# A change to a kernel

A Trainium2 kernel in raw Bass. Each change is traced through the code before it is run; then its result is given, and at the end why.

## The inputs

From the reference program:

~~~python
D_MODEL = 1024
BATCH = 1
SEQ = 128
DEPTH = 1
DEC_BATCH = 1
DEC_SEQ = 512
PAST_LEN = 128
GRID_W = 64
ROPE_BASE = 10000.0
EPS = 1e-6
NEG_INF = -1e30
Q_BLOCK = 128
A_HEADS = 4
A_HEAD_DIM = 64
A_V_DIM = 2 * A_HEAD_DIM
A_WIDTH = A_HEADS * A_V_DIM
B_HEADS = 8
B_KV_HEADS = 2
B_GROUP = B_HEADS // B_KV_HEADS
B_HEAD_DIM = 64
B_WIDTH = B_HEADS * B_HEAD_DIM
WINDOW = 128
QA_COLS = A_HEADS * 2 * A_HEAD_DIM
KA_COLS = A_HEADS * 2 * A_HEAD_DIM
VA_COLS = A_WIDTH
QB_COLS = B_WIDTH
KB_COLS = B_KV_HEADS * B_HEAD_DIM
VB_COLS = B_KV_HEADS * B_HEAD_DIM
GATE_COLS = 2 * D_MODEL
IN_COLS = QA_COLS + KA_COLS + VA_COLS + QB_COLS + KB_COLS + VB_COLS + GATE_COLS
N_GROUPS = 4
EXPERTS_PER_GROUP = 8
N_EXPERTS = N_GROUPS * EXPERTS_PER_GROUP
TOP_K = 2
D_EXPERT = 512
MOE_BLOCK = 128
kernel_name = "hybrid_diffattn_swa_hmoe_dit_step"
_drawn_inputs = setup_inputs
def setup_inputs(seed: int = 0) -> dict:
    key = jax.random.key(seed)
    ks = iter(jax.random.split(key, 40))
    f = jnp.float32
    def nrm(shape, scale=1.0):
        return jax.random.normal(next(ks), shape, f) * scale
    def gain(shape):
        return 1.0 + nrm(shape, 0.05)
    D = D_MODEL
    return {
        'x_prompt': nrm((BATCH, SEQ, D)),
        'x_sample': nrm((DEC_BATCH, DEC_SEQ, D)),
        'c': nrm((DEC_BATCH, D)),
        'cache_diff_k': nrm((DEC_BATCH, DEPTH, PAST_LEN, A_HEADS, 2, A_HEAD_DIM)),
        'cache_diff_v': nrm((DEC_BATCH, DEPTH, PAST_LEN, A_HEADS, A_V_DIM)),
        'cache_swa_k': nrm((DEC_BATCH, DEPTH, PAST_LEN, B_KV_HEADS, B_HEAD_DIM)),
        'cache_swa_v': nrm((DEC_BATCH, DEPTH, PAST_LEN, B_KV_HEADS, B_HEAD_DIM)),
        'c_ctx': nrm((D,)),
        'w_ada': nrm((DEPTH, D, 6 * D), 0.5 * D ** -0.5),
        'b_ada': nrm((DEPTH, 6 * D), 0.01),
        'g_pre_mix': gain((DEPTH, D)),
        'g_post_mix': gain((DEPTH, D)),
        'g_pre_ffn': gain((DEPTH, D)),
        'g_post_ffn': gain((DEPTH, D)),
        'w_in': nrm((DEPTH, D, IN_COLS), D ** -0.5),
        'lam_q1': nrm((DEPTH, A_HEAD_DIM), 0.1),
        'lam_k1': nrm((DEPTH, A_HEAD_DIM), 0.1),
        'lam_q2': nrm((DEPTH, A_HEAD_DIM), 0.1),
        'lam_k2': nrm((DEPTH, A_HEAD_DIM), 0.1),
        'g_diff_head': gain((DEPTH, A_V_DIM)),
        'sink': nrm((DEPTH, B_HEADS), 0.5),
        'w_proj_a': nrm((DEPTH, A_WIDTH, D), A_WIDTH ** -0.5),
        'w_proj_b': nrm((DEPTH, B_WIDTH, D), B_WIDTH ** -0.5),
        'w_out': nrm((DEPTH, D, D), D ** -0.5),
        'w_router_group': nrm((DEPTH, D, N_GROUPS), D ** -0.5),
        'b_router_group': nrm((DEPTH, N_GROUPS), 0.01),
        'w_router_expert': nrm((DEPTH, D, N_EXPERTS), D ** -0.5),
        'b_router_expert': nrm((DEPTH, N_EXPERTS), 0.01),
        'w_e1': nrm((DEPTH, N_EXPERTS, D, D_EXPERT), D ** -0.5),
        'w_e3': nrm((DEPTH, N_EXPERTS, D, D_EXPERT), D ** -0.5),
        'w_e2': nrm((DEPTH, N_EXPERTS, D_EXPERT, D), D_EXPERT ** -0.5),
    }
def setup_inputs(seed=0):
    import zlib
    import numpy as np
    out = dict(_drawn_inputs(seed))
    spreads = {}
    factors = {'g_post_ffn': 3.918, 'lam_k2': 2.694, 'sink': 8.0, 'b_router_expert': 3.017}
    for name, (base, spread) in spreads.items():
        noise = np.random.default_rng([zlib.crc32(name.encode()), seed]).standard_normal(out[name].shape)
        drawn = base * np.exp(spread * noise) if base else spread * noise
        out[name] = __import__('jax').numpy.asarray(drawn.astype(out[name].dtype))
    for name, factor in factors.items():
        out[name] = (out[name] * factor).astype(out[name].dtype)
    return out
~~~

## The kernel

This version passes the check below. Parts that the changes do not touch are left out, as marked.

~~~python
from contextlib import ExitStack
import numpy as np
import concourse.bass as bass
from concourse import mybir
ALU = mybir.AluOpType
ACT = mybir.ActivationFunctionType
F32 = mybir.dt.float32
F32R = mybir.dt.float32r
BF16 = mybir.dt.bfloat16
I32 = mybir.dt.int32
U32 = mybir.dt.uint32
AX = mybir.AxisListType
P = 128
D = 1024
KD = D // P
# ... lines 16 to 19 left out
AH, HD, AV = 4, 64, 128
BH, BKV, BG = 8, 2, 4
# ... lines 22 to 30 left out
SCALE = HD ** -0.5
# ... lines 32 to 44 left out
    for i, (kind, _, _) in enumerate(units):
# ... lines 46 to 49 left out
def attention_steps():
    steps = [("diff", 0, h, [(0, 1)], 1, [1], 0) for h in range(AH)]
# ... lines 52 to 62 left out
def build(nc, t):
# ... lines 64 to 66 left out
    steps = attention_steps()
    NSTEP = len(steps)
    NDIFF = AH * NT
    NOUT = 2 * NT
    last_step = {q: max(i for i, s in enumerate(steps) if s[6] == q) for q in range(NOUT)}
    with ExitStack() as ctx:
        def sem(name):
            return ctx.enter_context(nc.semaphore(name))
        base = (nc.sbuf_base + 31) // 32 * 32
        place = [base]
        def at(name, cols, dt=F32, offset=None):
# ... lines 78 to 109 left out
        pt = at("pt", 2 * 8 * P)
        ident = at("ident", P)
# ... lines 112 to 124 left out
        stat = at("stat", 64)
# ... lines 126 to 128 left out
        gh = at("gh", 1)
# ... lines 130 to 136 left out
        orow = at("orow", 512)
        osq_base = place[0]
        osq = at("osq", 512)
# ... lines 140 to 163 left out
        of = rows[:, 3840:3840 + 512]
# ... lines 165 to 168 left out
        ah = act_hi[:, :].rearrange("p (k n) -> p k n", k=KD)
        al = act_lo[:, :].rearrange("p (k n) -> p k n", k=KD)
# ... lines 171 to 185 left out
        def rb(name, cols, dt=F32):
# ... lines 187 to 204 left out
        rr = at("window_norms", 16)
# ... lines 206 to 229 left out
        psum = ctx.enter_context(nc.psum_tensor("psum", [P, 8 * 512], F32))
        def bank(b, n=1):
            return psum[:, b * 512:(b + n) * 512]
# ... lines 233 to 312 left out
        ex_done = sem("exp_done")
        pa_done = sem("probabilities_ready")
        pt_done = sem("probabilities_transposed")
        pt_dve = sem("transposes_copied_by_vector")
        pt_act = sem("transposes_copied_by_scalar")
        pv_done = sem("values_summed")
        o_cp = sem("attention_output_copied")
        o_ready = sem("attention_rows_ready")
        of_done = sem("attention_columns_copied")
        oh_done = sem("attention_hi_done")
        ol_done = sem("attention_lo_done")
# ... lines 324 to 378 left out
        head_sum = sem("head_squares_summed")
# ... lines 380 to 382 left out
        uses = []
        def groups(i):
            kind, _, _, _, nk, _, _ = steps[i]
            n = nk if kind == "diff" else 2 * nk
            return [list(range(a, min(a + 4, n))) for a in range(0, n, 4)]
        def copier(i, j):
            return "act" if (steps[i][0] == "diff") == (j == 0) else "dve"
        def ex_at(i):
            kind, w = steps[i][0], steps[i][4] * P
            a = 1280 * (i % 2 if kind == "diff" else i % 3)
# ... lines 393 to 416 stand in the diff
            if kind == "diff" and nk > 1:
                return psum[:, b * 512 + P:b * 512 + P + 2 * w].rearrange("p (m n) -> p m n", m=2)
            return psum[:, b * 512:(b + 2) * 512].rearrange("p (m n) -> p m n", m=2)[:, :, 0:w]
        def qk_section(x):
            if x < 4:
                return kaT[:, x * NKT * P:(x + 1) * NKT * P], ka_part(False, x), ka_part(True, x)
            if x < 8:
                return qaT[:, (x - 4) * TOK:(x - 3) * TOK], qa_part(False, x - 4), qa_part(True, x - 4)
            if x == 8:
                return kbT[:, :], kb_part(False), kb_part(True)
            return qbT[:, (x - 9) * TOK:(x - 8) * TOK], qb_part(False, x - 9), qb_part(True, x - 9)
        EXC, total = [], 0
        for st in steps:
            total += 2 if st[0] == "diff" else 3
            EXC.append(total)
        NTR = 4 * NT
        UPR = 6 * NE
        before = [sum(1 for n in range(NU) if n % RAW_MIX == s) for s in range(RAW_MIX)] + [0] * (RAW_MOE - RAW_MIX)
        def raw_pair(i):
            if i < RAW_MIX:
                return raw_mix[:, i * UNIT:(i + 1) * UNIT]
            return raw_extra[:, (i - RAW_MIX) * UNIT:(i - RAW_MIX + 1) * UNIT]
        def out_place(q):
            st = steps[last_step[q]]
            k = 0 if st[0] == "diff" else 4
            return slice(None), slice(k, k + 4), slice(st[1] * P, (st[1] + 1) * P)
        def out_transpose(pe, q):
            n = use_no[("o", q, 0)]
# ... lines 445 to 468 stand in the diff
            for i in range(NT):
                sp.dma_start(xrow[:, i, :], x_src[i]).then_inc(x_in[i], 16)
            def load_unit(n):
                if n == 2:
                    sp.wait_ge(ada_mm, 5)
                elif n >= RAW_MIX:
                    kind, c, u = units[n - RAW_MIX]
                    if kind == "ada":
                        sp.wait_ge(ada_mm, 2 * c + u + 1)
                    else:
                        sp.wait_ge(lo_done, split_no[n - RAW_MIX] + 1)
                src, w = unit_src(n)
                sp.dma_start(raw(n % RAW_MIX)[:, :, 0:w], src).then_inc(raw_in[n % RAW_MIX], 16)
# ... lines 482 to 487 left out
            def load(src, slot, wait):
                if wait is not None:
                    sp.wait_ge(lo_done, wait)
                sp.dma_start(raw(slot), src).then_inc(raw_in[slot], 16)
# ... lines 492 to 497 left out
            def body(r, e, base, nxt):
# ... lines 499 to 502 left out
                for j, (src, slot) in enumerate(srcs):
                    load(src, slot, base + j)
            def a_round(r):
                s0 = NS + 6 * NE * r
                first(r, 0)
                if r == 0:
# ... lines 509 to 513 left out
                    for j, src in enumerate(srcs):
                        load(src, 2 + j, None)
# ... lines 516 to 537 left out
        def _(po):
# ... lines 539 to 568 left out
            rsqrt(stat[:, 8:8 + NT], stat[:, 0:NT], NT, 1.0 / D).then_inc(rstd_done, 1)
            lam_names = ["lam_q1", "lam_k1", "lam_q2", "lam_k2"]
            for i, name in enumerate(lam_names):
                po.dma_start(lam[:, i * HD:(i + 1) * HD], t[name][0].partition_broadcast(P)).then_inc(cache_in, 16)
# ... lines 573 to 624 left out
            for q in range(NOUT):
                if steps[last_step[q]][0] != "diff":
                    continue
                po.wait_ge(ex_done, EXC[last_step[q]])
# ... lines 629 to 631 left out
                po.wait_ge(head_sum, AH * (1 + sum(1 for x in range(q) if steps[last_step[x]][0] == "diff")))
# ... lines 633 to 635 left out
                o3 = orow[:, :].rearrange("p (h e) -> p h e", h=AH)
                po.tensor_tensor(o3, o3, stat[:, 24:28].unsqueeze(2).broadcast_to([P, AH, AV]), ALU.mult).then_inc(o_ready, 1)
            for g in range(4):
                branch, n = g % 2, g // 2
                for i in range(NT):
                    m = 5 * g + i
                    if m == 0:
                        po.wait_ge(pv_done, NSTEP)
# ... lines 644 to 652 left out
            rsqrt(stat[:, 8:8 + NT], stat[:, 0:NT], NT, 1.0 / D).then_inc(yrs, 1)
            for i in range(NT):
                po.wait_ge(yn, i + 1)
                po.wait_ge(x2_in[i], 16)
                po.tensor_tensor(xrow[:, i, :], xrow[:, i, :], yr[:, i, :], ALU.add).then_inc(x1_done, 1)
            po.wait_ge(x1sq, NT)
            rsqrt(stat[:, 40:40 + NT], stat[:, 32:32 + NT], NT, 1.0 / D).then_inc(x1rs, 1)
# ... lines 660 to 706 left out
            rsqrt(stat[:, 8:8 + NT], stat[:, 0:NT], NT, 1.0 / D).then_inc(c_rs, 1)
        @block.scalar
        def _(ac):
# ... lines 710 to 714 left out
            def split_hi(s):
                n = unit_of_split[s]
                _, w = unit_src(n)
# ... lines 718 to 722 left out
                ac.activation(whi(s % HL)[:, :, 0:w], raw(n % RAW_MIX)[:, :, 0:w], ACT.Copy).then_inc(hi_done, 1)
            for i in range(16):
                src = t["c_ctx"] if i < 8 else t["c"][0]
                if i % 8 == 0:
                    ac.dma_start(vecs[i:i + 8, :], src.rearrange("(k p) -> k p", p=P)).then_inc(small_in, 16)
# ... lines 728 to 734 left out
            for x, i in enumerate((0, 2, 4)):
# ... lines 736 to 738 left out
                ac.activation(squares_a[:, :], xrow[:, i, :], ACT.Square, accum_out=stat[:, i:i + 1]).then_inc(sq_done, 1)
            split_hi(0)
            ac.wait_ge(rstd_done, 1)
            for i in (0, 2, 4):
                ac.activation(xrow[:, i, :], xrow[:, i, :], ACT.Copy, scale=stat[:, 8 + i:9 + i]).then_inc(xn_done, 1)
            for k in range(1, KD, 2):
                ac.wait_ge(xt_done, k + 1)
                ac.activation(xT[:, k * TOK:(k + 1) * TOK], psum[:, 1024:1024 + TOK], ACT.Copy).then_inc(xt_a, 1)
            for k in range(KD):
                ac.wait_ge(hf_done, k + 1)
                ac.activation(ah[:, k, :], hf[:, (k % 2) * TOK:(k % 2 + 1) * TOK], ACT.Copy).then_inc(hh_done, 1)
# ... lines 750 to 753 left out
            ac.activation(ka_v[:, :, P:2 * P], bank(5).rearrange("p (h n) -> p h n", h=4), ACT.Copy).then_inc(kc_cp, 1)
            ac.activation(kbT[:, P:2 * P], bank(7)[:, 0:P], ACT.Copy).then_inc(kc_cp, 1)
            tr = 0
            def qk_high(x):
                whole, high, _ = qk_section(x)
                ac.activation(high, whole, ACT.Copy).then_inc(qk_hi, 1)
            def copy_transposed(c, i):
# ... lines 761 to 764 left out
                if c == 4:
                    ac.activation(kbT[:, key:key + P], bank(b)[:, 0:P], ACT.Copy).then_inc(zt_cp, 1)
                else:
                    dst = {0: qa_v[:, :, i * P:(i + 1) * P], 1: ka_v[:, :, key:key + P], 3: qb_v[:, :, i * P:(i + 1) * P]}[c]
                    ac.activation(dst, bank(b).rearrange("p (h n) -> p h n", h=4), ACT.Copy).then_inc(zt_cp, 1)
                tr += 1
            for c in range(9):
# ... lines 772 to 781 left out
                for i in range(NT):
# ... lines 783 to 789 left out
                    if c == 2:
                        ac.activation(va_v[:, 1 + i, :], bank(i), ACT.Copy).then_inc(acc_free, 1)
                    elif c == 4:
                        link(ac.activation(zs[:, i, 0:P], bank(i)[:, 0:P], ACT.Copy))
                        ac.activation(vb_v[:, 1 + i, :], bank(i)[:, P:2 * P], ACT.Copy).then_inc(acc_free, 1)
                    elif c >= 5:
                        ac.activation(zs[:, i, :], bank(i), ACT.Sigmoid).then_inc(acc_free, 1)
                    else:
                        ac.activation(zs[:, i, :], bank(i), ACT.Copy).then_inc(acc_free, 1)
# ... lines 799 to 802 left out
            def exponentials(i):
                kind, b, w = steps[i][0], i % 2, steps[i][4] * P
# ... lines 805 to 809 left out
                elif kind == "diff":
                    ac.wait_ge(pa_done, i - 1)
                elif NDIFF < i < NDIFF + 3:
                    ac.wait_ge(pa_done, i - 2)
                else:
                    last = max(i - 3, NDIFF - 2)
                    ac.wait_ge(pt_done, use_no[("p", last, len(groups(last)) - 1)] + 1)
                e = ex_at(i)
                for m in range(2):
                    total = soft[:, 16 * b + 2 + m:16 * b + 3 + m]
                    if kind == "diff" and m == 0:
                        total = map_sums[:, i:i + 1]
                    ac.activation(e[:, m * w:(m + 1) * w], s_view(i)[:, m, :], ACT.Exp, bias=soft[:, 16 * b + m:16 * b + m + 1],
                                  scale=SCALE, accum_out=total).then_inc(ex_done, 1)
                if kind == "swa":
                    ac.activation(soft[:, 16 * b + 4:16 * b + 6], soft[:, 16 * b + 10:16 * b + 12], ACT.Exp).then_inc(ex_done, 1)
# ... lines 826 to 842 stand in the diff
                    qk_high(7 + i)
                if NDIFF <= i < NDIFF + 2:
                    ac.wait_ge(s_done, NDIFF)
                    split_hi(18 + i - NDIFF)
            for q in flush.get(NSTEP, []):
                attention_hi(ac, q)
            for m in range(12):
                ac.wait_ge(b_tr, m + 1)
                ac.activation(br_v[:, m // 2, (m % 2) * 512:(m % 2) * 512 + 512], bank(5 + m % 2), ACT.Copy).then_inc(b_cp, 1)
            def split_merge(s):
# ... lines 853 to 857 left out
            for m in range(2 * NT):
                ac.wait_ge(mt_done, m + 1)
                i, j = m // 2, m % 2
                ac.activation(ah[:, 4 * j:4 * j + 4, i * P:(i + 1) * P], bank(5 + m % 3).rearrange("p (k n) -> p k n", k=4), ACT.Copy).then_inc(mh_done, 1)
# ... lines 862 to 864 left out
            for n in range(2):
                for i in range(NT):
# ... lines 867 to 869 left out
                    link(ac.activation(yr[:, i, n * 512:n * 512 + 512], bank(i), ACT.Copy))
                    ac.activation(osq[:, :], bank(i), ACT.Square, accum_out=stat[:, 48 + 5 * n + i:49 + 5 * n + i]).then_inc(y_cp, 1)
                if n == 0:
                    split_merge(25)
            for i in range(NT):
# ... lines 875 to 877 left out
                ac.activation(pt[:, 1024:2048], xrow[:, i, :], ACT.Square, accum_out=stat[:, 32 + i:33 + i]).then_inc(x1sq, 1)
            for m in range(2 * NT):
# ... lines 880 to 885 left out
                ac.activation(h2T[:, j * 512:j * 512 + 512], bank(5 + j), ACT.Copy).then_inc(h2t_cp, 1)
            ac.wait_ge(r_exp_in, 1)
            ac.activation(rex[:, :], rex[:, :], ACT.Exp).then_inc(r_exp, 1)
            def moe_split(r, k, slot, hl, land, used):
# ... lines 890 to 892 left out
                ac.activation(whi(hl), raw(slot), ACT.Copy).then_inc(hi_done, 1)
# ... lines 894 to 898 left out
            def x_high(n, par):
                ac.wait_ge(moe_xt, n + 1)
                ac.activation(act_hi[:, par * D:(par + 1) * D], bank(0, 2), ACT.Copy).then_inc(moe_xh, 1)
# ... lines 902 to 905 left out
            def expert(r, e, par, pair, last):
# ... lines 907 to 912 left out
                for j in splits:
                    if (not last and j == 5) or (last and j == 3):
                        ac.wait_ge(moe_gt, n + 1)
                        ac.activation(act_hi[:, 2 * D:2 * D + FE], bank(4), ACT.Copy).then_inc(moe_gh, 1)
# ... lines 917 to 922 left out
            def y_half(n, par, s6, pair, last):
                ac.wait_ge(moe_mm, s6 + (5 if last else 7))
                ac.wait_ge(moe_sc[par], pair * 16)
                ac.activation(ysb[:, par * D:par * D + 512], bank(5), ACT.Copy).then_inc(moe_ya, 1)
# ... lines 927 to 942 left out
            for m in range(4):
# ... lines 944 to 946 left out
                ac.activation(br_v[:, m // 2, (m % 2) * 512:(m % 2) * 512 + 512], bank(m), ACT.Copy).then_inc(g2_cp, 1)
            for i in range(NT):
# ... lines 949 to 951 left out
                ac.activation(pt[:, 1024:2048], raw_pair(i)[:, 0:D], ACT.Square, accum_out=stat[:, i:i + 1]).then_inc(c_sq, 1)
        @block.tensor
        def _(pe):
# ... lines 955 to 966 left out
            pe.transpose(bank(7)[:, 0:97], vecs[0:97, :], ident[0:97, 0:97]).then_inc(v_tr, 1)
# ... lines 968 to 1005 left out
            def cached_keys():
# ... lines 1007 to 1010 left out
                pe.transpose(bank(7)[:, 0:P], kcache[:, 512:640], ident[:, :]).then_inc(kc_tr, 1)
# ... lines 1012 to 1024 left out
            for c in range(9):
                w = 256 if c == 4 else 512
                for u in range(2):
# ... lines 1028 to 1032 left out
                    for i in range(NT):
# ... lines 1034 to 1036 left out
                        product(bank(i)[:, 0:w], [(4 * u + kk, kk) for kk in range(4)], whi(s % HL)[:, :, 0:w], wlo(s % HL)[:, :, 0:w],
                                lambda k: ah[:, k, sl], lambda k: al[:, k, sl], u == 0, u == 1, s < 2 and i == 0).then_inc(tile_mm, 1)
# ... lines 1039 to 1051 left out
            def three(out, q, k, first, stop):
                for x, (qx, kx) in enumerate(((0, 0), (1, 0), (0, 1))):
# ... lines 1054 to 1059 left out
            def scores(i):
                nonlocal halves
                kind, tile, h, runs, nk, _, _ = steps[i]
# ... lines 1063 to 1067 left out
                pe.wait_ge(qk_lo, 5 + h if kind == "diff" else 10 + h)
                base_ = 3 * (i % 2) * 512
                rows_ = [slice(HD * m, HD * m + HD) for m in range(2)]
                toks = slice(tile * P, (tile + 1) * P)
                part = qa_part if kind == "diff" else qb_part
                q = [[part(low, h)[rows_[m], toks] for low in range(2)] for m in range(2)]
                def keys(m, k0, w):
                    return [(ka_part(low, h) if kind == "diff" else kb_part(low))[rows_[m], k0:k0 + w] for low in range(2)]
                if kind == "diff" and nk > 1:
                    k0, c = runs[0][0], base_ + P
                    side = [three(psum[:, c + 384:c + 640], q[0], keys(0, k0 + 384, 256), True, True),
                            three(psum[:, c + 896:c + 1280], q[1], keys(1, k0 + 256, 384), True, True)]
# ... lines 1080 to 1084 left out
                    side = [three(psum[:, c:c + 384], q[0], keys(0, k0, 384), True, True),
                            three(psum[:, c + 640:c + 896], q[1], keys(1, k0, 256), True, True)]
                    for n, (x, y) in enumerate(zip(*side)):
# ... lines 1088 to 1091 left out
                else:
                    masks = []
                    if kind == "swa" and tile:
                        lo_ = max(0, tile - 2)
                        masks = [((1 + j - lo_) * P, mk) for j, mk in ((tile - 2, maskL), (tile, maskR)) if 0 <= j < NLT]
                    col = 0
                    for n, (k0, w) in enumerate(runs):
                        end = n < len(runs) - 1 or not masks
                        out = [psum[:, base_ + m * 512 + col:base_ + m * 512 + col + w * P] for m in range(2)]
                        ins = side_by_side(three(out[0], q[0], keys(0, k0, w * P), True, end),
                                           three(out[1], q[1], keys(1, k0, w * P), True, end))
                        col += w * P
                    for m in range(2):
                        for x, (a, mk) in enumerate(masks):
# ... lines 1106 to 1115 stand in the diff
            for i in range(NSTEP):
                kind, tile, h, _, nk, vt, q = steps[i]
                b = i % 2
                w = nk * P
                for j, g in enumerate(groups(i)):
# ... lines 1121 to 1133 stand in the diff
                ptb = pt[:, b * 1024:(b + 1) * 1024]
                if kind == "diff":
                    for kt in range(nk):
                        if kt == 4:
                            wait_emptied(pe, use_no[("p", i, 1)])
                        ins = pe.matmul(bank(7)[:, h * P:(h + 1) * P], ptb[:, kt * P:(kt + 1) * P], va_v[:, vt[kt], h * P:(h + 1) * P],
                                        start=(kt == 0), stop=(kt == nk - 1))
                else:
                    for n in range(2):
                        for kt in range(nk):
                            x = n * nk + kt
                            if x == 4:
                                wait_emptied(pe, use_no[("p", i, 1)])
# ... lines 1147 to 1154 stand in the diff
            wait_emptied(pe, len(uses) - 1)
            for m in range(12):
                if m >= 2:
                    pe.wait_ge(b_cp, m - 1)
                for x in range(4):
                    col = (m // 2) * 8 + (m % 2) * 4 + x
                    ins = pe.matmul(bank(5 + m % 2)[:, x * P:(x + 1) * P], modr[:, col:col + 1].broadcast_to([P, P]), ident[:, :], start=True, stop=True)
                ins.then_inc(b_tr, 1)
            for g in range(4):
                s = 18 + g
                pe.wait_ge(lo_done, s + 1)
                for i in range(NT):
# ... lines 1167 to 1169 left out
                    pe.wait_ge(ol_done, q + 1)
                    pe.wait_ge(oh_done, q + 1)
                    sl = slice(i * P, (i + 1) * P)
                    product(bank(i), [(4 * (g % 2) + kk, kk) for kk in range(4)], whi(s % HL), wlo(s % HL),
                            lambda k: ah[:, k, sl], lambda k: al[:, k, sl], True, True).then_inc(tile_mm, 1)
            for m in range(2 * NT):
                i, j = m // 2, m % 2
                pe.wait_ge(mix_done, 15 + i + 1)
                if m < 3:
                    pe.wait_ge(b_cp, 12)
                    pe.wait_ge(o_cp, NOUT)
# ... lines 1181 to 1183 left out
                for x in range(4):
                    k = 4 * j + x
                    ins = pe.transpose(bank(5 + m % 3)[:, x * P:(x + 1) * P], xrow[:, i, k * P:(k + 1) * P], ident[:, :])
                ins.then_inc(mt_done, 1)
            for n in range(2):
                for u in range(2):
                    s = 22 + 2 * n + u
                    pe.wait_ge(lo_done, s + 1)
                    for i in range(NT):
# ... lines 1193 to 1198 left out
                        product(bank(i), [(4 * u + kk, kk) for kk in range(4)], whi(s % HL), wlo(s % HL),
                                lambda k: ah[:, k, sl], lambda k: al[:, k, sl], u == 0, u == 1).then_inc(tile_mm, 1)
# ... lines 1201 to 1296 left out
        def _(ve):
# ... lines 1298 to 1302 left out
            def split_lo(s):
                n = unit_of_split[s]
                _, w = unit_src(n)
                ve.wait_ge(hi_done, s + 1)
                ve.tensor_tensor(wlo(s % HL)[:, :, 0:w], raw(n % RAW_MIX)[:, :, 0:w], whi(s % HL)[:, :, 0:w].bitcast(F32), ALU.subtract).then_inc(lo_done, 1)
# ... lines 1308 to 1316 left out
            ve.tensor_tensor(fold[:, :], fold[:, :], ident[:, 96:98], ALU.add).then_inc(fold_done, 1)
# ... lines 1318 to 1322 left out
            def ada_modulation(a):
                c = ada_chunk(a)
                ve.wait_ge(ada_col, a + 1)
                ve.tensor_tensor(mc[:, 4 * c:4 * c + 4, :], ada_bank(a)[:, 0:8].rearrange("p (j s) -> p j s", s=2),
                                 vT[:, 16 + 4 * c:20 + 4 * c].unsqueeze(2).broadcast_to([P, 4, 2]), ALU.add).then_inc(mod_part, 1)
# ... lines 1328 to 1332 left out
            def h_slice(k):
# ... lines 1334 to 1343 left out
                ve.tensor_scalar(f[:, 0:P], x[:, 0:P], mx4[:, 0, k, 0:1], mc[:, k, 0:1], ALU.mult, ALU.add).then_inc(hf_done, 1)
            def h_low(k):
                ve.wait_ge(hh_done, k + 1)
                ve.tensor_tensor(al[:, k, :], hf[:, (k % 2) * TOK:(k % 2 + 1) * TOK], ah[:, k, :].bitcast(F32), ALU.subtract).then_inc(hl_done, 1)
            for x, i in enumerate((1, 3)):
# ... lines 1349 to 1351 left out
                ve.tensor_tensor_reduce(squares_v[:, :], xrow[:, i, :], xrow[:, i, :], 1.0, 0.0, ALU.mult, ALU.add, stat[:, i:i + 1]).then_inc(sq_v, 1)
            ve.wait_ge(rstd_done, 1)
            for i in (1, 3):
                ve.tensor_scalar(xrow[:, i, :], xrow[:, i, :], stat[:, 8 + i:9 + i], None, ALU.mult).then_inc(xn_v, 1)
            split_lo(0)
            for k in range(0, KD, 2):
                ve.wait_ge(xt_done, k + 1)
                ve.tensor_copy(xT[:, k * TOK:(k + 1) * TOK], psum[:, 0:TOK]).then_inc(xt_v, 1)
# ... lines 1360 to 1382 left out
            def qk_low(x):
                whole, high, low = qk_section(x)
                ve.wait_ge(qk_hi, x + 1)
                ve.tensor_tensor(low, whole, high.bitcast(F32), ALU.subtract).then_inc(qk_lo, 1)
            rope_no = [0]
            def rope(c, i):
# ... lines 1389 to 1411 left out
                ve.tensor_tensor(of_, of_, rt[:, n_ % 2, 0:w], ALU.add).then_inc(rope_done, 1)
# ... lines 1413 to 1430 left out
            def g8(c0):
                return vT[:, c0:c0 + 8].unsqueeze(2).broadcast_to([P, 8, 2])
            link(ve.tensor_tensor(mr[:, 0], mc[:, 16:24, :], g8(72), ALU.mult))
            link(ve.tensor_scalar(mr[:, 1], mc[:, 32:40, :], 1.0, None, ALU.add))
# ... lines 1435 to 1438 left out
            for x in range(2):
                ve.tensor_tensor_reduce(osq[:, x * HD:(x + 1) * HD], lam[:, 2 * x * HD:(2 * x + 1) * HD], lam[:, (2 * x + 1) * HD:(2 * x + 2) * HD],
                                        1.0, 0.0, ALU.mult, ALU.add, lamv[:, x:x + 1]).then_inc(lam_part, 1)
# ... lines 1442 to 1444 left out
            link(ve.tensor_tensor(lamv[:, 4:5], lamv[:, 3:4], lamv[:, 2:3], ALU.subtract))
            link(ve.tensor_scalar(lamv[:, 4:5], lamv[:, 4:5], -LAMBDA_INIT, None, ALU.add))
            def maximum(i):
                kind, b = steps[i][0], i % 2
# ... lines 1449 to 1451 left out
                if kind == "diff":
                    ve.tensor_scalar(so[:, 0:2], so[:, 8:10], -SCALE, None, ALU.mult).then_inc(mx_done, 1)
                else:
                    g = steps[i][2]
                    ns = nsink[:, :].rearrange("p (n g) -> p n g", n=2)[:, :, g]
                    link(ve.scalar_tensor_tensor(so[:, 0:2], so[:, 8:10], -SCALE, ns, ALU.mult, ALU.min))
                    ve.tensor_tensor(so[:, 10:12], so[:, 0:2], ns, ALU.subtract).then_inc(mx_done, 1)
            def combine(i):
                kind, b, w = steps[i][0], i % 2, steps[i][4] * P
                so = soft[:, 16 * b:16 * b + 16]
                ve.wait_ge(ex_done, EXC[i])
                if kind == "diff":
                    link(ve.reciprocal(so[:, 6:7], so[:, 3:4]))
                    link(ve.scalar_tensor_tensor(so[:, 7:8], map_sums[:, i:i + 1], lamv[:, 4:5], so[:, 6:7], ALU.mult, ALU.mult))
                    if i >= 2:
                        ve.wait_ge(pt_done, use_no[("p", i - 2, len(groups(i - 2)) - 1)] + 1)
                    ve.scalar_tensor_tensor(ax[:, b, 0:w], ex_at(i)[:, w:2 * w], so[:, 7:8], ex_at(i)[:, 0:w], ALU.mult, ALU.add).then_inc(pa_done, 1)
                else:
                    g, q = steps[i][2], steps[i][6]
                    link(ve.tensor_tensor(so[:, 2:4], so[:, 2:4], so[:, 4:6], ALU.add))
                    r8 = rr[:, 8 * (q % 2):8 * (q % 2) + 8].rearrange("p (n g) -> p n g", n=2)[:, :, g]
                    ve.reciprocal(r8, so[:, 2:4]).then_inc(pa_done, 1)
            def output(q):
                i = last_step[q]
# ... lines 1476 to 1513 stand in the diff
                    split_lo(18 + i - NDIFF)
            output(NOUT - 1)
            for q in flush.get(NSTEP, []):
                attention_lo(ve, q)
            split_lo(20)
            for g in range(4):
                for i in range(NT):
                    m, n = 5 * g + i, g // 2
                    ve.wait_ge(tile_mm, 5 * (18 + g) + i + 1)
                    ve.wait_ge(g_in[m % 2], 16 * (m // 2 + 1))
                    if m == 0:
                        ve.wait_ge(oh_done, NOUT)
# ... lines 1526 to 1528 left out
                    else:
                        ve.wait_ge(mix_done, m)
                        link(ve.tensor_tensor(mtmp, bank(i), gst[:, m % 2, :], ALU.mult))
                        ve.tensor_tensor(dst, dst, mtmp, ALU.add).then_inc(mix_done, 1)
                if g < 2:
                    split_lo(21 + g)
            for m in range(2 * NT):
# ... lines 1536 to 1538 left out
                ve.tensor_tensor(al[d], bank(5 + m % 3).rearrange("p (k n) -> p k n", k=4), ah[d].bitcast(F32), ALU.subtract).then_inc(ml_done, 1)
# ... lines 1540 to 1544 left out
            ve.tensor_tensor(stat[:, 0:5], stat[:, 48:53], stat[:, 53:58], ALU.add).then_inc(ysum, 1)
            ve.wait_ge(yrs, 1)
            ve.wait_ge(b_cp, 12)
            for i in range(NT):
                ve.scalar_tensor_tensor(yr[:, i, :], yr[:, i, :], stat[:, 8 + i:9 + i], br_v[:, min(i, 1), :], ALU.mult, ALU.mult).then_inc(yn, 1)
            ve.wait_ge(x1rs, 1)
            for i in range(NT):
                link(ve.scalar_tensor_tensor(yr[:, i, :], xrow[:, i, :], stat[:, 40 + i:41 + i], br_v[:, 2 + min(i, 1), :], ALU.mult, ALU.mult))
                ve.tensor_tensor(yr[:, i, :], yr[:, i, :], br_v[:, 4 + min(i, 1), :], ALU.add).then_inc(h2_done, 1)
            ve.wait_ge(rl_done, NT)
            L = rL[:, :].rearrange("p (t n) -> p t n", t=NT)
            link(ve.tensor_tensor(L, bank(7)[:, 0:NT * NR].rearrange("p (t n) -> p t n", t=NT), br[:, :].unsqueeze(1).broadcast_to([P, NT, NR]), ALU.add))
            def s5(x):
                return rsm[:, x * NT:(x + 1) * NT]
            def wide(a, n):
                return a.unsqueeze(2).broadcast_to([P, NT, n])
# ... lines 1561 to 1565 left out
            io = iota32[:, :].unsqueeze(1).broadcast_to([P, NT, NE])
# ... lines 1567 to 1584 left out
            ve.tensor_tensor(E3[:, :, 4:5], s5(4).unsqueeze(2), s5(2).unsqueeze(2), ALU.subtract).then_inc(r_exp_in, 1)
# ... lines 1586 to 1621 left out
            def moe_lo(ready, slot, hl):
                ve.wait_ge(hi_done, ready)
                ve.tensor_tensor(wlo(hl), raw(slot), whi(hl).bitcast(F32), ALU.subtract).then_inc(lo_done, 1)
            def x_low(n, par):
                ve.wait_ge(moe_xh, n + 1)
                ve.tensor_tensor(act_lo[:, par * D:(par + 1) * D], bank(0, 2), act_hi[:, par * D:(par + 1) * D].bitcast(F32), ALU.subtract).then_inc(moe_xl, 1)
            def expert(r, e, par, pair, last):
# ... lines 1629 to 1632 left out
                for j in ([2, 3] if last else [2, 3, 4, 5, 6, 7]):
# ... lines 1634 to 1638 left out
                    if (not last and j == 5) or (last and j == 3):
                        ve.wait_ge(moe_gh, n + 1)
                        ve.tensor_tensor(act_lo[:, 2 * D:2 * D + FE], bank(4), act_hi[:, 2 * D:2 * D + FE].bitcast(F32), ALU.subtract).then_inc(moe_gl, 1)
# ... lines 1642 to 1660 left out
            for i in range(NT):
# ... lines 1662 to 1665 left out
                ve.scalar_tensor_tensor(y2[:, 0:D], y2[:, D:2 * D], wk[:, NT + i:NT + i + 1], y2[:, 0:D], ALU.mult, ALU.add).then_inc(c_sum, 1)
            ve.wait_ge(c_rs, 1)
            ve.wait_ge(g2_cp, 4)
            for i in range(NT):
                y2 = raw_pair(i)
                ve.scalar_tensor_tensor(y2[:, 0:D], y2[:, 0:D], stat[:, 8 + i:9 + i], br_v[:, min(i, 1), :], ALU.mult, ALU.mult).then_inc(c_part, 1)
                ve.wait_ge(c_part, NT + i + 1)
                ve.tensor_tensor(xrow[:, i, :], xrow[:, i, :], y2[:, 0:D], ALU.add).then_inc(c_out, 1)
# ... lines 1674 to 1685 left out
    both = np.stack([np.concatenate([c, c], -1), np.concatenate([-s, s], -1)], 1).astype(np.float32)
# ... lines 1687 to 1703 left out
~~~

## The check

Each version is built for the chip and then run in the instruction-level simulator with its race detector on. The run must end, and the outputs must be finite and agree with the reference within bounds. A version can fail by a data race, a semaphore race, a deadlock, NaN or inf, wrong values, a read of memory that it has not written, or a refusal by the build. The simulator fills memory that was never written with NaN and refuses most reads of bytes that still belong to an earlier tile.

## Change 1, to the kernel above

~~~diff
--- before.py
+++ after.py
@@ -393,24 +393,36 @@
             return rows[:, a:a + 2 * w]
         flush = {}
         for q in range(NOUT):
-            flush.setdefault(min(last_step[q] + 2, NSTEP), []).append(q)
+            flush.setdefault(min(last_step[q] + 3, NSTEP), []).append(q)
         for i in range(NSTEP):
             for j in range(len(groups(i))):
                 uses.append(("p", i, j, copier(i, j)))
             for q in flush.get(i, []):
-                uses.append(("o", q, 0, "dve"))
+                uses.append(("o", q, 0, None))
         for q in flush.get(NSTEP, []):
-            uses.append(("o", q, 0, "dve"))
+            uses.append(("o", q, 0, None))
         use_no = {(k, i, j): n for n, (k, i, j, _) in enumerate(uses)}
-        made = {n: n + 1 for n in range(len(uses))}
+        def place_of(n):
+            k, i, j, _ = uses[n]
+            return i % 2 if k == "p" and steps[i][0] == "diff" and j == 1 else 2
+        def columns_at(n):
+            x = place_of(n)
+            return bank(6) if x == 2 else psum[:, x * 1536 + 1408:x * 1536 + 1536]
         emptied, count = {}, {"dve": 0, "act": 0}
         for n, (_, _, _, e) in enumerate(uses):
-            count[e] += 1
-            emptied[n] = (e, count[e])
-        N_DVE, N_ACT = count["dve"], count["act"]
+            if e:
+                count[e] += 1
+                emptied[n] = count[e]
         def wait_emptied(eng, n):
-            e, v = emptied[n]
-            eng.wait_ge(pt_dve if e == "dve" else pt_act, v)
+            k, q, _, e = uses[n]
+            if k == "o":
+                eng.wait_ge(ol_done, q + 1)
+            else:
+                eng.wait_ge(pt_dve if e == "dve" else pt_act, emptied[n])
+        def wait_place(eng, n):
+            same = [x for x in range(n) if place_of(x) == place_of(n)]
+            if same:
+                wait_emptied(eng, same[-1])
         def s_view(i):
             kind, _, _, _, nk, _, _ = steps[i]
             b, w = 3 * (i % 2), nk * P
@@ -445,24 +457,25 @@
             pe.wait_ge(o_cp, q + 1)
             if steps[last_step[q]][0] == "diff":
                 pe.wait_ge(o_ready, 1 + sum(1 for x in range(q) if steps[last_step[x]][0] == "diff"))
-            wait_emptied(pe, n - 1)
+            wait_place(pe, n)
             for x in range(4):
                 ins = pe.transpose(bank(6)[:, x * P:(x + 1) * P], orow[:, x * P:(x + 1) * P], ident[:, :])
             ins.then_inc(pt_done, 1)
         def attention_hi(ac, q):
-            ac.wait_ge(pt_dve, emptied[use_no[("o", q, 0)]][1])
-            ac.activation(ah[out_place(q)], of.rearrange("p (k n) -> p k n", k=4), ACT.Copy).then_inc(oh_done, 1)
+            ac.wait_ge(pt_done, use_no[("o", q, 0)] + 1)
+            cols = bank(6).rearrange("p (k n) -> p k n", k=4)
+            if steps[last_step[q]][0] == "diff":
+                ac.activation(ah[out_place(q)], cols, ACT.Copy, scale=gh[:, 0:1]).then_inc(oh_done, 1)
+            else:
+                ac.activation(ah[out_place(q)], cols, ACT.Copy).then_inc(oh_done, 1)
         def attention_lo(ve, q):
-            n = use_no[("o", q, 0)]
-            ve.wait_ge(pt_done, n + 1)
-            if q:
-                ve.wait_ge(ol_done, q)
+            ve.wait_ge(oh_done, q + 1)
+            cols = bank(6).rearrange("p (k n) -> p k n", k=4)
+            high = ah[out_place(q)].bitcast(F32)
             if steps[last_step[q]][0] == "diff":
-                ve.tensor_scalar(of, bank(6), gh[:, 0:1], None, ALU.mult).then_inc(pt_dve, 1)
+                ve.scalar_tensor_tensor(al[out_place(q)], cols, gh[:, 0:1], high, ALU.mult, ALU.subtract).then_inc(ol_done, 1)
             else:
-                ve.tensor_copy(of, bank(6)).then_inc(pt_dve, 1)
-            ve.wait_ge(oh_done, q + 1)
-            ve.tensor_tensor(al[out_place(q)], of.rearrange("p (k n) -> p k n", k=4), ah[out_place(q)].bitcast(F32), ALU.subtract).then_inc(ol_done, 1)
+                ve.tensor_tensor(al[out_place(q)], cols, high, ALU.subtract).then_inc(ol_done, 1)
         block = ctx.enter_context(nc.Block())
         @block.sync
         def _(sp):
@@ -826,17 +839,23 @@
             exponentials(0)
             exponentials(1)
             for i in range(NSTEP):
+                for q in range(NOUT):
+                    if last_step[q] == i - 1 and steps[i - 1][0] == "diff":
+                        ac.wait_ge(pv_done, i)
+                        if q:
+                            ac.wait_ge(pt_done, use_no[("o", q - 1, 0)] + 1)
+                        ac.activation(orow[:, :], bank(7), ACT.Copy).then_inc(o_cp, 1)
                 for j, g in enumerate(groups(i)):
                     if copier(i, j) == "act":
                         ac.wait_ge(pt_done, use_no[("p", i, j)] + 1)
                         if i >= 2:
                             ac.wait_ge(pv_done, i - 1)
                         a, w = (i % 2) * 1024 + 512 * j, len(g) * P
-                        ac.activation(pt[:, a:a + w], bank(6)[:, 0:w], ACT.Copy).then_inc(pt_act, 1)
+                        ac.activation(pt[:, a:a + w], columns_at(use_no[("p", i, j)])[:, 0:w], ACT.Copy).then_inc(pt_act, 1)
+                for q in flush.get(i, []):
+                    attention_hi(ac, q)
                 if i + 2 < NSTEP:
                     exponentials(i + 2)
-                for q in flush.get(i, []):
-                    attention_hi(ac, q)
                 if 1 <= i < 6:
                     if i == 1:
                         ac.wait_ge(tile_mm, 5 * 18)
@@ -1106,10 +1125,6 @@
                             a += base_ + m * 512
                             ins = pe.matmul(psum[:, a:a + P], ident16[:, :], mk[:, :], start=False, stop=(x == len(masks) - 1))
                 ins.then_inc(s_done, 1)
-            prev = [None]
-            def turn(n):
-                if n:
-                    wait_emptied(pe, n - 1)
             scores(0)
             scores(1)
             scores(2)
@@ -1121,13 +1136,15 @@
                     n = use_no[("p", i, j)]
                     if j == 0:
                         pe.wait_ge(pa_done, i + 1)
-                    turn(n)
+                    wait_place(pe, n)
                     src = ax[:, b, :] if kind == "diff" else ex_at(i)
                     for x, kt in enumerate(g):
-                        ins = pe.transpose(bank(6)[:, x * P:(x + 1) * P], src[:, kt * P:(kt + 1) * P], ident[:, :])
+                        ins = pe.transpose(columns_at(n)[:, x * P:(x + 1) * P], src[:, kt * P:(kt + 1) * P], ident[:, :])
                     ins.then_inc(pt_done, 1)
                     if j == 0 and i + 3 < NSTEP:
                         scores(i + 3)
+                for q_ in flush.get(i, []):
+                    out_transpose(pe, q_)
                 wait_emptied(pe, use_no[("p", i, 0)])
                 if i == 0 or steps[i - 1][6] != q:
                     pe.wait_ge(o_cp, q)
@@ -1147,8 +1164,6 @@
                             ins = pe.matmul(bank(7)[:, n * 256 + h * HD:n * 256 + (h + 1) * HD], ptb[:, x * P:(x + 1) * P],
                                             vb_v[:, vt[kt], n * HD:(n + 1) * HD], start=(kt == 0), stop=(kt == nk - 1))
                 ins.then_inc(pv_done, 1)
-                for q_ in flush.get(i, []):
-                    out_transpose(pe, q_)
             for q_ in flush.get(NSTEP, []):
                 out_transpose(pe, q_)
             pe.wait_ge(mod_done, 2)
@@ -1476,38 +1491,46 @@
                 ve.wait_ge(pv_done, i + 1)
                 if q:
                     ve.wait_ge(pt_done, use_no[("o", q - 1, 0)] + 1)
-                if steps[i][0] == "diff":
-                    ve.tensor_copy(orow[:, :], bank(7)).then_inc(o_cp, 1)
-                    ve.wait_ge(o_cp, q + 1)
-                    for h in range(AH):
-                        a = orow[:, h * AV:(h + 1) * AV]
-                        ve.tensor_tensor_reduce(osq[:, h * AV:(h + 1) * AV], a, a, 1.0, 0.0, ALU.mult, ALU.add, stat[:, 16 + h:17 + h]).then_inc(head_sum, 1)
-                else:
-                    ve.wait_ge(pa_done, i + 1)
-                    o3 = orow[:, :].rearrange("p (h d) -> p h d", h=BH)
-                    ve.tensor_tensor(o3, bank(7).rearrange("p (h d) -> p h d", h=BH),
-                                     rr[:, 8 * (q % 2):8 * (q % 2) + 8].unsqueeze(2).broadcast_to([P, BH, HD]), ALU.mult).then_inc(o_cp, 1)
+                ve.wait_ge(pa_done, i + 1)
+                o3 = orow[:, :].rearrange("p (h d) -> p h d", h=BH)
+                ve.tensor_tensor(o3, bank(7).rearrange("p (h d) -> p h d", h=BH),
+                                 rr[:, 8 * (q % 2):8 * (q % 2) + 8].unsqueeze(2).broadcast_to([P, BH, HD]), ALU.mult).then_inc(o_cp, 1)
+            def head_squares(q):
+                ve.wait_ge(o_cp, q + 1)
+                for h in range(AH):
+                    a = orow[:, h * AV:(h + 1) * AV]
+                    ve.tensor_tensor_reduce(osq[:, h * AV:(h + 1) * AV], a, a, 1.0, 0.0, ALU.mult, ALU.add, stat[:, 16 + h:17 + h]).then_inc(head_sum, 1)
+            def columns(i):
+                for j, g in enumerate(groups(i)):
+                    if copier(i, j) == "dve":
+                        n = use_no[("p", i, j)]
+                        ve.wait_ge(pt_done, n + 1)
+                        if i >= 2:
+                            ve.wait_ge(pv_done, i - 1)
+                        a, w = (i % 2) * 1024 + 512 * j, len(g) * P
+                        ve.tensor_copy(pt[:, a:a + w], columns_at(n)[:, 0:w]).then_inc(pt_dve, 1)
             maximum(0)
             maximum(1)
             combine(0)
             maximum(2)
             for i in range(NSTEP):
-                for j, g in enumerate(groups(i)):
-                    if copier(i, j) == "dve":
-                        ve.wait_ge(pt_done, use_no[("p", i, j)] + 1)
-                        if i >= 2:
-                            ve.wait_ge(pv_done, i - 1)
-                        a, w = (i % 2) * 1024 + 512 * j, len(g) * P
-                        ve.tensor_copy(pt[:, a:a + w], bank(6)[:, 0:w]).then_inc(pt_dve, 1)
+                diff = steps[i][0] == "diff"
+                if not diff:
+                    columns(i)
                 for q in range(NOUT):
-                    if last_step[q] == i - 1:
+                    if last_step[q] == i - 1 and steps[i - 1][0] == "swa":
                         output(q)
                 if i + 1 < NSTEP:
                     combine(i + 1)
+                if diff:
+                    columns(i)
+                for q in flush.get(i, []):
+                    attention_lo(ve, q)
+                for q in range(NOUT):
+                    if last_step[q] == i - 1 and steps[i - 1][0] == "diff":
+                        head_squares(q)
                 if i + 3 < NSTEP:
                     maximum(i + 3)
-                for q in flush.get(i, []):
-                    attention_lo(ve, q)
                 if 1 <= i < 6:
                     qk_low(7 + i)
                 if NDIFF <= i < NDIFF + 2:
~~~

### Trace

1. Hunks in order.
- H1: `flush` moves from `last_step+2` to `+3`; "o" uses lose their copier; new `place_of`, `columns_at` (bank 6, or columns `x*1536+1408 : +1536`), `wait_place`; `wait_emptied` of an "o" use waits on `ol_done`.
- H2: `out_transpose` uses `wait_place`; `attention_hi` (ACT) and `attention_lo` (DVE) read bank 6 directly; `of` drops out.
- H3: ACT copies bank 7 to `orow` for diff outputs (`o_cp`); reads `columns_at`; `attention_hi` moves before `exponentials(i+2)`.
- H4: `turn` removed.
- H5, H6: transposes go to `columns_at(n)` behind `wait_place`; `out_transpose` moves before the value matmuls.
- H7: DVE `output` keeps the swa branch; `head_squares`, `columns` split off; loop reordered.

2. Step layout. 640 tokens give NT = 5, NDIFF = 20, NOUT = 10. `4 * NT` and the window groups give 20 diff steps then 20 swa steps, four per q: last_step = 3, 7, ..., 39. The tail of `attention_steps` is left out. Steps 0-3 have nk = 1; latent diff steps have nk = 5, so groups [0..3], [4]. flush: q at step 4q+6 (6, 10, ..., 38), q = 9 at 40.

3. New PSUM place. Place 0 is columns 1408..1535 (bank 2), place 1 is 2944..3071 (bank 5). Scores of parity b cover `c .. c+1280` with c = b*1536+128, i.e. 128..1407. The bytes are disjoint, and the width 128 matches group [4]. But columns 1024..1407 of the scores share bank 2. The Trainium skill, PSUM — Partial Sum Buffer, states that two engines in one bank and quadrant collide even at disjoint columns. So the question is bank order.

4. Who touches bank 2 around ("p", i, 1), i even, e.g. i = 4?
- `exponentials(4)` read it before: `combine(4)` waits `ex_done` EXC[4], and PE waits `pa_done` 5 before the transposes.
- `scores(6)` was issued on PE in trip 3 (after j = 0), and writes 128..1407.
- `maximum(6)` is issued at the end of DVE trip 3 and reads those scores. DVE trip 3 runs `combine(4)` (pa_done = 5), `columns(3)`, and `maximum(6)` last.
- PE trip 4: waits `pa_done` 5, `wait_place` for bank 6 (last place-2 use: ("p",3,0), ACT copy), transposes j = 0, `scores(7)`, then j = 1 into 1408..1535 behind `wait_place` on ("p",2,1), which does not exist; for i = 6 it is ("p",4,1), the copy of DVE trip 4.

5. Does anything order the j = 1 transpose of step i against `maximum(i+2)`? PE has seen `pa_done` i+1, raised by `combine(i)` in DVE trip i-1, before `maximum(i+2)` of that trip. `wait_emptied(("p",i-1,1))` in PE trip i-1 waits for `columns(i-1)`, also before `maximum(i+2)`. `scores(i+3)` overwrites parity i+1 scores; its waits are in lines left out, but what it needs is `exponentials(i+1)` done, which follows `maximum(i+1)`, not `maximum(i+2)`. The printed lines carry no wait from PE on `mx_done` i+3. So the PE write of bank 2 (i = 4) and the DVE read of bank 2 in `maximum(6)` have no printed order. The read of `maximum` is itself left out; `so[:, 8:10]` is the reduced maximum of `s_view(i)`, which spans into bank 2.

6. ACT side, same bank. ACT trip 4: copies ("p",4,0) after `pt_done` of use ("p",4,0), then `exponentials(6)`, which reads `s_view(6)`, map 1 at columns 768..1407, banks 1 and 2. Its printed wait for diff is `ac.wait_ge(pa_done, i - 1)` = 5, already met. After the same `pt_done`, PE runs `scores(7)` and then the transpose ("p",4,1) into bank 2. No ACT wait names use ("p",4,1), and PE cannot wait for `exponentials(6)` in `scores(7)`, which needs only step 5. Then DVE trip 4 runs `combine(5)` (waits EXC[5]) and `columns(4)`: `ve.tensor_copy(pt[...], columns_at(n)[:, 0:w])` reads bank 2 with waits `pt_done` and `pv_done` 3 only. `exponentials(6)` comes after `exponentials(5)` on ACT and is waited on by neither. So PE write against ACT read, and DVE read against ACT read, in bank 2 are unordered, first at i = 4, again for every i up to 17 with bank 5 for odd i. In the old code all of these went to bank 6, which no score touches. This is a PSUM bank conflict on every schedule's dependency graph.

7. Byte-level order of the new place. Write ("p",6,1) waits for the copy of ("p",4,1) by `pt_dve`; closed. When swa scores start, `scores(20)` writes banks 0-1 only; bank 2 is not reused by them.

8. Bank 6 with "o" uses, q = 0 at step 6. PE: ("p",6,0), scores(9), ("p",6,1), `out_transpose(0)` waits `o_cp` 1, `o_ready` 1, ACT copy of ("p",6,0). `pt_done` order matches `uses`. ACT: copy, then `attention_hi(0)` after `pt_done`. DVE: `attention_lo(0)` waits `oh_done` 1, so the two reads of bank 6 are serial. Next place-2 write ("p",7,0) waits `ol_done` 1. Ordered throughout.

9. Deadlock in that chain? DVE trip 6: `combine(7)` needs `exponentials(7)` from ACT trip 5; `columns(6)` needs PE j = 1; `attention_lo(0)` needs `out_transpose(0)`, which needs `o_ready`, from `head_squares(0)` in DVE trip 4. `scores(9)` needs `exponentials(7)`, ACT trip 5. ACT trip 4 `o_cp`: waits `pv_done` 4; PE trip 4 waits `o_cp` 1 after its transposes. For q = 1 at ACT trip 8: waits `out_transpose(0)`, trip 6. swa: `output(8)` at DVE trip 36 waits `out_transpose(7)`, trip 34. `output(9)` after the loop waits `out_transpose(8)`, trip 38. No cycle appears.

10. `o_cp` now has two incrementers. ACT gives 1..5, the last in trip 20; DVE gives 6 in trip 24 after `pv_done` 24, and PE trip 20 waited `o_cp` 5. The count is unambiguous.

11. `orow` and `stat[16:20]`. ACT overwrite for q waits `out_transpose(q-1)`, which followed `o_ready` and the head sums. `head_squares(q)` waits `o_cp` q+1. Closed by those waits.

12. Values. hi = rounded `cols*gh`, lo = `cols*gh - high`; one PSUM tensor input each, `gh` a pointer in SBUF. Transposes clear written-bits of bank 2, but the score groups there are complete, since PE issues them whole earlier. `gh` has its writer in lines left out; ACT reads it only after `pt_done` of step 6, well downstream.

13. Weighing. Semaphore counts, values and liveness hold. The fault is steps 5-6: the fifth transpose now lands in bank 2 or 5, where ACT and DVE read the scores of step i+2 with no wait between, and the DVE copy meets the ACT exponentials there. The first case is step 4 against step 6. The residual doubt is the left-out waits in `scores` and `exponentials`, which could not order step i+2 without stalling on themselves for the ACT pair. The forecast is a data race by PSUM bank conflict.

Verdict before the run: it fails with a data race (chance of passing: 10 in 100).

### Result

The version failed with a data race.

~~~text
PsumBankConflict: PSUM bank conflict (core 0): PE WRITE(psum) and the earlier Activation READ(psum) both use PSUM bank 2, partitions 0-31, and nothing orders them: the earlier instruction is Activation instruction #149 and engine PE is only synchronized with Activation instructions through #144.
Prior Instruction I-1841 : ACT Activation out=[dt.float32@rows_54_set+640:[[5120, 128], [1, 640]], dt.float32@soft_95_set+3:[[32, 128], [1, 1]]] in=[dt.float32@psum_set+768:[[4096, 128], [1, 640]], dt.float32@soft_95_set+1:[[32, 128], [1, 1]], 0.125, 0] func=ActivationFunctionType.Exp  update:S[exp_done]++1
Current Instruction I-4858 :  PE Matmult out=[dt.float32@psum_set+1408:[[4096, 128], [1, 128]]] in=[dt.float32@ident_71_set:[[128, 128], [1, 128]], dt.float32@rows_54_set+3072:[[5120, 128], [1, 128]]] start_tensor_calc=True stop_tensor_calc=True is_transpose=True tile_size=(128, 128) tile_position=(0, 0)  update:S[probabilities_transposed]++1
~~~

## Trying a fix

Step 6 found this. `columns_at` puts the transpose at 1408 in bank 2, beside the `Exp` read of 768..1407; PE knows Activation only through #144, not #149. PE must wait for `exponentials(i + 2)`, which follows `maximum(i + 2)`; the later DVE copy is then ordered too.

~~~diff
--- before.py
+++ after.py
@@ -853,8 +853,8 @@
                         a, w = (i % 2) * 1024 + 512 * j, len(g) * P
                         ac.activation(pt[:, a:a + w], columns_at(use_no[("p", i, j)])[:, 0:w], ACT.Copy).then_inc(pt_act, 1)
+                if i + 2 < NSTEP:
+                    exponentials(i + 2)
                 for q in flush.get(i, []):
                     attention_hi(ac, q)
-                if i + 2 < NSTEP:
-                    exponentials(i + 2)
                 if 1 <= i < 6:
                     if i == 1:
@@ -1138,4 +1138,6 @@
                         pe.wait_ge(pa_done, i + 1)
                     wait_place(pe, n)
+                    if kind == "diff" and j == 1 and i + 2 < NDIFF:
+                        pe.wait_ge(ex_done, EXC[i + 2])
                     src = ax[:, b, :] if kind == "diff" else ex_at(i)
                     for x, kt in enumerate(g):
~~~

The wait orders both score readers before the transpose, and the wait on ("p",i,1) at `kt == 4` protects its copy from `scores(i + 4)`. `attention_hi` moves behind the exponentials; left in front, it would deadlock at step 6. Steps 18 and 19 need no wait, as swa scores leave banks 2 and 5 alone, and waiting at 18 would deadlock, because `exponentials(20)` waits for that transpose. The remaining risk is another order hidden in left-out lines. Chance of passing: 85 in 100.

The patched version passed the check.

The pass confirms an order that covers the reported pair and blocks no step; the patched version was not run on a chip. The patch cures the fault and keeps the new places in banks 2 and 5. It gives up the overlap of the fifth transpose with `exponentials(i + 2)`, and the early `attention_hi`, also at later flush steps where no new wait requires that. That a wait at step 18 would deadlock rests on the printed conditions in `exponentials`.

## Why change 1 failed

The rule is the one that the Trainium skill, PSUM — Partial Sum Buffer, gives: two engines in one bank and quadrant need an order, even at disjoint columns.

Before the change every probability transpose went to `bank(6)`, which no score occupies, so the wait on use `n - 1` was enough. `wait_place` orders only the users of one place, and the readers of the scores are not among them.

A chip would be harmed when the two overlap: the skill page reports `PSUM_COLLISION` and wrong read data (not run).

The trace in hindsight. The forecast before the first run was right. Step 6 decided it, with the bank arithmetic of step 3.

Step 6, "PE cannot wait for `exponentials(6)` in `scores(7)`", and step 13, "without stalling on themselves", are false at i = 4: `exponentials(6)` needs only PE work issued before `scores(7)`, so such a wait could be met. Among the steps up to 17, the stall is real at the flush steps 6, 10 and 14, where `attention_hi` precedes `exponentials(i + 2)` and waits for `out_transpose`, which PE issues after `scores(i + 3)`. The patched version shows the way out: with `attention_hi` moved behind, PE waits for `exponentials(i + 2)` before the fifth transpose, and the run ends.

Step 6, "again for every i up to 17", is false for the PE write against the Exp at those flush steps: in the failing version the wait in `attention_hi` puts the Exp after `out_transpose`, and so after the fifth transpose. The DVE copy against the Exp stays unordered there.

Step 4, "and `maximum(6)` last", is not exact, since `qk_low(10)` follows it in DVE trip 3; nothing turned on it.

Step 5 rested on the left-out read in `maximum`. Neither that conflict nor the DVE copy against the Exp was reported. The wait of the patched version orders the copy after the Exp, and the read in `maximum` too, if `exponentials` waits for `mx_done` in its left-out lines, as is likely.

To carry over. When a PE output moves into spare columns of a PSUM bank, list every access by another engine to that bank in the same partition quadrants, including those of later pipeline steps already in flight, and find an order, either way round, for each. Do the same for the copy that reads the moved output. A wait on the previous user of the same columns does not cover them.
